# A change to a kernel

A Trainium2 kernel in Tile for eight cores. Each change is traced through the code before it is run; then its result is given, and at the end why.

## The inputs

From the reference program:

~~~python
D_MODEL = 1024
BATCH = 1
SEQ = 1024
DEPTH = 1
HEAD_DIM = 64
N_HEADS_A = 8
N_HEADS_B = 4
N_HEADS_MEM = 4
W_A = N_HEADS_A * HEAD_DIM
W_B = N_HEADS_B * HEAD_DIM
W_M = N_HEADS_MEM * HEAD_DIM
MIX_WIDTH = W_A + W_B + W_M
DILATED_PATTERNS = ((128, 1), (512, 4), (2048, 16))
N_IDX_HEADS = 8
IDX_DIM = 64
TOPK_MAX = 256
N_MEM = 256
Q_BLOCK = 128
RMS_EPS = 1e-6
SPLIT_SIZES = (W_A, W_A, W_A, W_B, HEAD_DIM, HEAD_DIM, W_M, MIX_WIDTH,
               N_IDX_HEADS * IDX_DIM, IDX_DIM, N_IDX_HEADS)
IN_COLS = W_A * 3 + W_B + 2 * HEAD_DIM + W_M + MIX_WIDTH + N_IDX_HEADS * IDX_DIM + IDX_DIM + N_IDX_HEADS
kernel_name = "hybrid_dilated_dsa_memory_block"
_drawn_inputs = setup_float32
def setup_float32(seed: int = 0) -> dict:
    key = jax.random.key(0)
    ks = jax.random.split(key, 8)
    f32 = jnp.float32
    x = jax.random.normal(ks[0], (BATCH, SEQ, D_MODEL), f32)
    mem = jax.random.normal(ks[1], (BATCH, N_MEM, D_MODEL), f32)
    g_in = 1.0 + 0.01 * jax.random.normal(ks[2], (DEPTH, D_MODEL), f32)
    g_mem = 1.0 + 0.01 * jax.random.normal(ks[3], (DEPTH, D_MODEL), f32)
    w_in = jax.random.normal(ks[4], (DEPTH, D_MODEL, IN_COLS), f32) * (D_MODEL ** -0.5)
    w_mem_kv = jax.random.normal(ks[5], (DEPTH, D_MODEL, 2 * W_M), f32) * (D_MODEL ** -0.5)
    w_out = jax.random.normal(ks[6], (DEPTH, MIX_WIDTH, D_MODEL), f32) * (MIX_WIDTH ** -0.5)
    g_final = 1.0 + 0.01 * jax.random.normal(ks[7], (D_MODEL,), f32)
    return {"x": x, "mem": mem, "g_in": g_in, "g_mem": g_mem, "w_in": w_in,
            "w_mem_kv": w_mem_kv, "w_out": w_out, "g_final": g_final}
def setup_float32(seed=0):
    import zlib
    import numpy as np
    out = dict(_drawn_inputs(seed))
    spreads = {}
    factors = {'g_in': 4.214, 'g_mem': 8.0, 'g_final': 5.722}
    for name, (base, spread) in spreads.items():
        noise = np.random.default_rng([zlib.crc32(name.encode()), seed]).standard_normal(out[name].shape)
        drawn = base * np.exp(spread * noise) if base else spread * noise
        out[name] = __import__('jax').numpy.asarray(drawn.astype(out[name].dtype))
    for name, factor in factors.items():
        out[name] = (out[name] * factor).astype(out[name].dtype)
    return out
def setup_inputs():
    return {k: jnp.asarray(v).astype(jnp.bfloat16) for k, v in setup_float32(0).items()}
~~~

## The kernel

This version passes the check below.

~~~python
from contextlib import ExitStack
import numpy as np
import concourse.bass as bass
from concourse import mybir
from concourse.replica_groups import get_cc_xor_peer_info
BF = mybir.dt.bfloat16
FH = mybir.dt.float16
F32 = mybir.dt.float32
AF = mybir.ActivationFunctionType
OP = mybir.AluOpType
AX = mybir.AxisListType
GROUPS = [list(range(8))]
T = 1024
NIT = 6
NEG = -60000.0
def input_shard_spec():
    ax = ("core_a", "core_b", "hbm")
    return {"x": (None, ax, None), "mem": (None, ax, None)}
def _toeplitz():
    q = np.arange(128)[:, None]
    u = np.arange(1024)[None, :]
    d = q - u + 896
    m = ((d >= 0) & (d <= 128)).astype(int) + ((d >= 0) & (d <= 512) & (d % 4 == 0)) + ((d >= 0) & (d % 16 == 0))
    return np.where(m > 0, np.log(np.maximum(m, 1)), NEG).astype(np.float16)
def kernel(tc, ins, outs):
    nc = tc.nc
    x, mem, w, wkv, wo = ins["x"][0], ins["mem"][0], ins["w_in"][0], ins["w_mem_kv"][0], ins["w_out"][0]
    gin, gmem, gfin = ins["g_in"], ins["g_mem"], ins["g_final"]
    pid = nc.sync.partition_id()
    c_id = nc.inline_tensor(np.eye(128, dtype=np.float16), name="c_id")
    c_T = nc.inline_tensor(_toeplitz(), name="c_T")
    kr = np.stack([np.ones(T), np.arange(T)]).astype(np.float16)
    c_kr = nc.inline_tensor(kr, name="c_kr")
    qb = np.zeros((2, 4, 128), np.float16)
    for h in range(4):
        qb[1, h] = 2.0 ** (-2 * (h + 1))
    c_qb = nc.inline_tensor(qb, name="c_qb")
    qa = np.zeros((8, 2, T), np.float16)
    for h in range(8):
        qa[h, 1] = 2.0 ** (-(h + 1))
    c_qa = nc.inline_tensor(qa, name="c_qa")
    tk = (np.arange(8)[:, None] * 128 + np.arange(128)[None]).astype(np.float32)[:, :, None]
    c_tok = nc.inline_tensor(tk, name="c_tok")
    n = np.arange(T)[:, None] + 1.0
    cn = np.where(n > 256, 1.0 / np.sqrt(np.maximum(n - 256, 1.0)), 1e15) * 1.001
    w3 = (cn + 1.001 / 16) * 3.0 ** -(np.arange(NIT + 1) + 1.0)[None]
    tab = np.concatenate([w3[:, :NIT], w3[:, 1:] - w3[:, :NIT], 2 * w3[:, 1:] - w3[:, :NIT], w3[:, :1] - cn, 2 * w3[:, :1] - cn, cn,
                          np.tile(np.arange(8.0)[None], (T, 1))], 1)
    c_w3 = nc.inline_tensor(tab.astype(np.float32).reshape(8, 128, -1), name="c_w3")
    with (
        tc.sbuf_pool(name="sb", bufs=1) as sb,
        tc.sbuf_pool(name="wk", bufs=3) as wk,
        tc.psum_pool(name="pbig", bufs=2) as pbig,
        tc.psum_pool(name="psm", bufs=4) as psm,
        ExitStack() as es,
    ):
        def big(dt=F32):
            return pbig.tile([128, 1024], dt, name="big")
        def small(shape=(128, 512), dt=F32):
            return psm.tile(list(shape), dt, name="small")
        def mm(out, lhsT, rhs, start, stop):
            nc.tensor.matmul(out, lhsT=lhsT, rhs=rhs, start=start, stop=stop)
        def after(load, inst):
            tc.add_manual_dep(load.ins, inst.ins.name,
                              mybir.DependencyInfo(mybir.DependencyClass.Sync, mybir.DependencyReason.DATA),
                              reason="later load")
        ET = mybir.EngineType
        wr = w.rearrange("(k p) c -> p k c", p=128)
        xo = sb.tile([128, 1024], BF, name="xo")
        ident = sb.tile([128, 128], FH, name="ident")
        g16 = sb.tile([16, 128], BF, name="g16")
        wI = sb.tile([128, 8, 584], BF, name="wI")
        mo = sb.tile([32, 1024], BF, name="mo")
        tok = sb.tile([128, 1], F32, name="tok")
        w3t = sb.tile([128, 3 * NIT + 11], F32, name="w3t")
        wB = sb.tile([128, 8, 384], BF, name="wB")
        wA = sb.tile([128, 8, 4, 64], BF, name="wA")
        wM = sb.tile([128, 8, 256], BF, name="wM")
        wKV = sb.tile([128, 8, 512], BF, name="wKV")
        tmask = sb.tile([128, 1024], FH, name="tmask")
        wG = sb.tile([128, 8, 512], BF, name="wG")
        woT = sb.tile([128, 8, 1024], BF, name="woT")
        gf = sb.tile([128, 1024], BF, name="gf")
        gf32 = sb.tile([128, 1024], BF, name="gf32")
        kA = sb.tile([66, 1024], FH, name="kA")
        kB = sb.tile([66, 1024], FH, name="kB")
        qA = sb.tile([66, 1024], FH, name="qA")
        qB = sb.tile([66, 4, 128], FH, name="qB")
        recv1 = sb.tile([128, 8, 128], FH, name="recv1")
        hAll = sb.tile([128, 8, 8, 128], FH, name="hAll")
        recv3 = sb.tile([128, 8, 322], FH, name="recv3")
        rA = sb.tile([128, 8, 64], FH, name="rA")
        yall = [sb.tile([128, 8, 256], BF, name=f"yall{c}") for c in range(4)]
        nhalf = sb.tile([128, 1], F32, name="nhalf")
        nc.gpsimd.memset(nhalf[:], -0.5)
        half = sb.tile([128, 1], F32, name="half")
        nc.gpsimd.memset(half[:], 0.5)
        for c, t in enumerate(yall):
            (nc.vector if c < 3 else nc.gpsimd).memset(t[:, 1:8, :], 0.0)
        es.enter_context(tc.manual_schedule(engines={ET.PE, ET.Activation, ET.DVE, ET.Pool, ET.SP}))
        cc = es.enter_context(tc.collective(
            replica_groups=GROUPS, sems=8,
            shared_outs=[recv1[:], hAll[:], recv3[:], rA[:]] + [t[:] for t in yall]))
        sem = cc.sems
        ld = nc.sync.dma_start
        ld(out=xo[:], in_=x)
        ld(out=ident[:], in_=c_id[:])
        ld(out=g16[0:8, :], in_=gin[0].rearrange("(k p) -> k p", p=128))
        ld(out=g16[8:16, :], in_=gmem[0].rearrange("(k p) -> k p", p=128))
        ld(out=wI[:], in_=wr[:, :, 3200:3784])
        ld(out=tok[:], in_=c_tok[bass.ds(pid, 1), :, :].rearrange("a p b -> (a p) b"))
        ld(out=w3t[:], in_=c_w3[bass.ds(pid, 1), :, :].rearrange("a p b -> (a p) b"))
        ld(out=mo[:], in_=mem)
        ld(out=wB[:], in_=wr[:, :, 1536:1920])
        ld(out=kA[64:66, :], in_=c_kr[:])
        ld(out=kB[64:66, :], in_=c_kr[:])
        ld(out=qA[64:66, :], in_=c_qa[bass.ds(pid, 1), :, :].rearrange("a p b -> (a p) b"))
        ld(out=qB[64:66, :, :], in_=c_qb[:])
        gp = small()
        mm(gp[:, 0:16], g16[:], ident[0:16, 0:16], True, True)
        g32 = sb.tile([128, 2, 8], F32, name="g32")
        def norm_stats(src, n, name):
            junk = sb.tile([n, 1024], BF, name=name + "_j")
            ss = sb.tile([n, 2], F32, name=name + "_ss")
            nc.scalar.activation(junk[:, 0:512], src[:, 0:512], AF.Square, accum_out=ss[:, 0:1])
            nc.vector.tensor_tensor_reduce(out=junk[:, 512:1024], in0=src[:, 512:1024], in1=src[:, 512:1024], scale=1.0,
                                           scalar=1024 * 1e-6, op0=OP.mult, op1=OP.add, accum_out=ss[:, 1:2])
            return ss
        def norm_scale(ss, n, name):
            ms = sb.tile([n, 1], F32, name=name + "_ms")
            nc.vector.tensor_scalar(out=ms[:], in0=ss[:, 0:1], scalar1=ss[:, 1:2], scalar2=1.0 / 1024, op0=OP.add, op1=OP.mult)
            r = sb.tile([n, 1], F32, name=name + "_r")
            nc.gpsimd.tensor_tensor(out=r[:], in0=ms[:], in1=nhalf[0:n, :], op=OP.pow)
            return r
        def scale_rows(src, r, n, name):
            xn = sb.tile([n, 1024], FH, name=name + "_xn")
            for hs in (slice(0, 512), slice(512, 1024)):
                nc.vector.tensor_scalar(out=xn[:, hs], in0=src[:, hs], scalar1=r[:, 0:1], scalar2=None, op0=OP.mult)
            return xn
        def norm_T(src, xn, n, gsel, name):
            hT = sb.tile([128, 8, n], FH, name=name + "_hT")
            pts = [small((128, 4, n), FH), small((128, 2, n), FH), small((128, 2, n), FH)]
            for i, (pt, k0) in enumerate(zip(pts, (0, 4, 6))):
                m = 4 if i == 0 else 2
                for k in range(m):
                    nc.tensor.transpose(pt[:, k, :], xn[:, (k0 + k) * 128:(k0 + k + 1) * 128], ident[0:n, 0:n])
            for pt, k0, m in ((pts[0], 0, 4), (pts[2], 6, 2)):
                nc.vector.tensor_tensor(out=hT[:, k0:k0 + m, :], in0=pt[:],
                                        in1=g32[:, gsel, k0:k0 + m].unsqueeze(2).to_broadcast([128, m, n]), op=OP.mult)
            for k in range(2):
                nc.scalar.activation(hT[:, 4 + k, :], pts[1][:, k, :], AF.Copy, scale=g32[:, gsel, 4 + k:5 + k])
            return hT
        sx = norm_stats(xo, 128, "x")
        rx = norm_scale(sx, 128, "x")
        nc.vector.tensor_copy(g32[:].rearrange("p a b -> p (a b)"), gp[:, 0:16])
        io = sb.tile([128, 1024], F32, name="io")
        nc.gpsimd.iota(io[:], pattern=[[1, 1024]], base=0, channel_multiplier=0, allow_small_or_imprecise_dtypes=True)
        vA = sb.tile([128, 8, 65], FH, name="vA")
        nc.gpsimd.memset(vA[:, :, 64:65], 2.0)
        vM = sb.tile([128, 4, 2, 65], FH, name="vM")
        nc.gpsimd.memset(vM[:, :, :, 64:65], 2.0)
        send3 = sb.tile([128, 322], FH, name="send3")
        nc.gpsimd.memset(send3[64:128, 0:128], 0.0)
        nc.gpsimd.memset(send3[:, 192:194], 2.0)
        hT = norm_T(xo, scale_rows(xo, rx, 128, "x"), 128, 0, "x")
        send1 = sb.tile([128, 128], FH, name="send1")
        ps = small()
        for k in range(8):
            for a in range(2):
                mm(ps[a * 64:a * 64 + 64, 0:128], wI[:, k, 512:576], hT[:, k, :], k == 0, k == 7)
        nc.scalar.copy(send1[:], ps[:, 0:128])
        inc = cc.remote_dma_broadcast_einops(recv1[:], send1[:], remote_sem=sem[0], repeat="R p f -> S p R f")
        cc.wait_inc(sem[0], inc, acquire=[recv1[:]])
        inc = cc.remote_dma_broadcast_einops(hAll[:], hT[:], remote_sem=sem[1], repeat="R p k f -> S p R k f")
        cc.wait_inc(sem[1], inc, acquire=[hAll[:]])
        ps = small()
        for k in range(8):
            mm(ps[:, 0:8], hT[:, k, :], wI[:, k, 576:584], k == 0, k == 7)
        wIs = sb.tile([128, 8], F32, name="wIs")
        nc.vector.tensor_copy(wIs[:], ps[:, 0:8])
        diag = sb.tile([128, 8, 128], FH, name="diag")
        for h in range(8):
            nc.vector.tensor_scalar(out=diag[:, h, :], in0=ident[:], scalar1=wIs[:, h:h + 1], scalar2=None, op0=OP.mult)
        caus = sb.tile([128, 1024], F32, name="caus")
        nc.vector.tensor_scalar(out=caus[:], in0=io[:], scalar1=tok[:, 0:1], scalar2=-1e30, op0=OP.is_gt, op1=OP.mult)
        smm = norm_stats(mo, 32, "m")
        qI = sb.tile([128, 4, 128], FH, name="qI")
        for t in range(4):
            ps = small()
            for k in range(8):
                mm(ps[:, 0:128], wI[:, k, t * 128:(t + 1) * 128], hT[:, k, :], k == 0, k == 7)
            evq = nc.scalar.activation(qI[:, t, :], ps[:, 0:128], AF.Copy, scale=0.125)
        first = ld(out=wKV[:], in_=wkv.rearrange("(k p) c -> p k c", p=128))
        after(first, evq)
        for i, off in enumerate((0, 512, 1024, 2176)):
            ld(out=wA[:, :, i, :], in_=wr[:, :, bass.ds(pid * 64 + off, 64)])
        ld(out=wG[:], in_=wr[:, :, 2688:3200])
        ld(out=wM[:], in_=wr[:, :, 1920:2176])
        ld(out=tmask[:], in_=c_T[:])
        score = [small(), small()]
        rls = {}
        def relu(eng, out, src):
            if eng == "A":
                nc.scalar.activation(out, src, AF.Relu)
            else:
                nc.vector.tensor_scalar(out=out, in0=src, scalar1=0.0, scalar2=None, op0=OP.max)
        def lgt(t):
            pr, c = t // 2, t % 2
            rl = wk.tile([128, 1024], FH, name="rl")
            if t % 3 < 2:
                lg = big()
                pieces = [lg[:, 0:512], lg[:, 512:1024]]
            else:
                pieces = [small()[:], small()[:]]
            for a in range(2):
                mm(pieces[a], qI[a * 64:a * 64 + 64, pr, :], recv1[a * 64:a * 64 + 64, c * 4:(c + 1) * 4, :], True, True)
            if t % 3 < 2:
                relu("AD"[t % 3], rl[:], lg[:])
            else:
                for a in range(2):
                    relu("AD"[a], rl[:, a * 512:(a + 1) * 512], pieces[a])
            rls[t] = rl
        def acc(t):
            pr, c = t // 2, t % 2
            for a in range(2):
                h = pr * 2 + a
                mm(score[c][:], diag[:, h, :], rls[t][:, a * 512:(a + 1) * 512], h == 0, h == 7)
        for t in range(10):
            if t < 8:
                lgt(t)
            if t >= 2:
                acc(t - 2)
            if t == 5:
                rm = norm_scale(smm, 32, "m")
        ssq = sb.tile([128, 2], F32, name="ssq")
        ssb = sb.tile([128, 1024], F32, name="ssb")
        jd = sb.tile([128, 1024], BF, name="jd")
        ja = sb.tile([128, 1024], BF, name="ja")
        for c in range(2):
            cs, ds = slice(c * 512, (c + 1) * 512), slice(512 - c * 512, 1024 - c * 512)
            nc.vector.tensor_tensor(out=ssb[:, cs], in0=score[c][:], in1=caus[:, cs], op=OP.add)
            nc.scalar.activation(ja[:, ds], score[1 - c][:], AF.Square, accum_out=ssq[:, c:c + 1])
        sq = sb.tile([128, 1], F32, name="sq")
        nc.vector.tensor_tensor(out=sq[:], in0=ssq[:, 0:1], in1=ssq[:, 1:2], op=OP.add)
        rt = sb.tile([128, 1], F32, name="rt")
        nc.gpsimd.tensor_tensor(out=rt[:], in0=sq[:], in1=half[:], op=OP.pow)
        wt = sb.tile([128, 3 * NIT + 3], F32, name="wt")
        nc.vector.tensor_scalar(out=wt[:], in0=w3t[:, 0:3 * NIT + 3], scalar1=rt[:, 0:1], scalar2=None, op0=OP.mult)
        sect = {"p1": wt[:, 3 * NIT:3 * NIT + 1], "p2": wt[:, 3 * NIT + 1:3 * NIT + 2]}
        sh = wt[:, 3 * NIT + 2:3 * NIT + 3]
        ssp = sb.tile([128, 1024], F32, name="ssp")
        def count(i):
            c2 = wk.tile([128, 1], F32, name="c2")
            nc.scalar.activation(ja[:], ssb[:], AF.Sign, bias=sect["p2"], scale=-1.0, accum_out=c2[:])
            c1 = wk.tile([128, 1], F32, name="c1")
            nc.vector.tensor_scalar(out=jd[:], in0=ssb[:], scalar1=sect["p1"], scalar2=None, op0=OP.is_ge, op1=OP.add, accum_out=c1[:])
            sect["c"] = c1, c2
        def narrow(i):
            (c1, c2), p1, wi = sect["c"], sect["p1"], wt[:, i:i + 1]
            q1 = wk.tile([128, 1], F32, name="q1")
            q2 = wk.tile([128, 1], F32, name="q2")
            if i < NIT - 1:
                nc.vector.tensor_tensor(out=q2[:], in0=p1, in1=wt[:, 2 * NIT + i:2 * NIT + i + 1], op=OP.add)
                nc.vector.tensor_tensor(out=q1[:], in0=p1, in1=wt[:, NIT + i:NIT + i + 1], op=OP.add)
            else:
                nc.vector.tensor_tensor(out=q2[:], in0=p1, in1=sh, op=OP.add)
                nc.vector.tensor_scalar(out=q1[:], in0=p1, scalar1=wi, scalar2=sh, op0=OP.subtract, op1=OP.add)
            a1 = wk.tile([128, 1], F32, name="a1")
            nc.vector.tensor_scalar(out=a1[:], in0=c1[:], scalar1=255.5, scalar2=wi, op0=OP.is_ge, op1=OP.mult)
            a2 = wk.tile([128, 1], F32, name="a2")
            nc.vector.tensor_scalar(out=a2[:], in0=c2[:], scalar1=512.5, scalar2=wi, op0=OP.is_le, op1=OP.mult)
            n1 = wk.tile([128, 1], F32, name="n1")
            n2 = wk.tile([128, 1], F32, name="n2")
            nc.vector.scalar_tensor_tensor(out=n2[:], in0=a1[:], scalar=a2[:, 0:1], in1=q2[:], op0=OP.add, op1=OP.add)
            nc.vector.scalar_tensor_tensor(out=n1[:], in0=a1[:], scalar=a2[:, 0:1], in1=q1[:], op0=OP.add, op1=OP.add)
            sect["p1"], sect["p2"] = n1[:, 0:1], n2[:, 0:1]
        mn = scale_rows(mo, rm, 32, "m")
        count(0)
        ps = small()
        for k in range(8):
            mm(ps[0:64, 0:128], wB[:, k, 256:320], hT[:, k, :], k == 0, k == 7)
        for k in range(8):
            mm(ps[:, 128:192], hT[:, k, :], wB[:, k, 320:384], k == 0, k == 7)
        nc.scalar.copy(send3[0:64, 0:128], ps[0:64, 0:128])
        nc.scalar.copy(send3[:, 128:192], ps[:, 128:192])
        ps = small()
        for t in range(2):
            for k in range(8):
                mm(ps[:, t * 128:(t + 1) * 128], wB[:, k, t * 128:(t + 1) * 128], hT[:, k, :], k == 0, k == 7)
        dv = qB[0:64, :, :].rearrange("p (t a) f -> p t a f", a=2)
        for a in range(2):
            nc.scalar.activation(dv[:, :, a, :], ps[a * 64:a * 64 + 64, 0:256].rearrange("p (t f) -> p t f", t=2), AF.Copy, scale=0.125)
        mT = norm_T(mo, mn, 32, 1, "m")
        ps = small()
        for j in range(4):
            for k in range(8):
                mm(ps[:, j * 32:(j + 1) * 32], wKV[:, k, j * 128:(j + 1) * 128], mT[:, k, :], k == 0, k == 7)
        ev3 = nc.scalar.copy(send3[:, 194:322], ps[:, 0:128])
        after(ld(out=woT[:], in_=wo.rearrange("(k p) c -> p k c", p=128)), ev3)
        ld(out=gf[:], in_=gfin[:].unsqueeze(0).to_broadcast([128, 1024]))
        inc = cc.remote_dma_broadcast_einops(recv3[:], send3[:], remote_sem=sem[2], repeat="R p f -> S p R f")
        cc.wait_inc(sem[2], inc, acquire=[recv3[:]])
        nc.gpsimd.tensor_scalar(out=ssp[:], in0=ssb[:], scalar1=sh, scalar2=None, op0=OP.add)
        gA = sb.tile([128, 8, 64], FH, name="gA")
        gs = sb.tile([128, 512], FH, name="gs")
        qM = sb.tile([128, 2, 128], FH, name="qM")
        vMT = sb.tile([128, 2, 256], FH, name="vMT")
        nc.gpsimd.tensor_copy(kB[0:64, :].rearrange("p (r f) -> p r f", r=8), recv3[0:64, :, 0:128])
        nc.gpsimd.tensor_copy(vMT[:].rearrange("p t (r f) -> p t r f", r=8), recv3[:, :, 258:322].rearrange("p r (t f) -> p t r f", t=2))
        wqk = wA[:].rearrange("p k a c -> p k (a c)")
        def f_qk(c):
            ps = small()
            for k in range(8):
                mm(ps[:], wqk[:, k, 0:128], hAll[:, c * 4:(c + 1) * 4, k, :], k == 0, k == 7)
            nc.scalar.activation(qA[0:64, c * 512:(c + 1) * 512], ps[0:64, :], AF.Copy, scale=0.125)
            nc.scalar.copy(kA[0:64, c * 512:(c + 1) * 512], ps[64:128, :])
        def silu2(dst, t, g):
            nc.gpsimd.tensor_tensor(out=t[:], in0=t[:], in1=g[:], op=OP.mult)
            nc.gpsimd.tensor_tensor(out=dst, in0=t[:], in1=g[:], op=OP.add)
        def f_v(c):
            ps = small((128, 4, 128))
            for b in range(4):
                for k in range(8):
                    mm(ps[:, b, :], hAll[:, c * 4 + b, k, :], wqk[:, k, 128:256], k == 0, k == 7)
            t1 = wk.tile([128, 4, 64], FH, name="th2")
            t2 = wk.tile([128, 4, 64], FH, name="th3")
            nc.scalar.copy(vA[:, c * 4:(c + 1) * 4, 0:64], ps[:, :, 0:64])
            nc.scalar.activation(t1[:], ps[:, :, 64:128], AF.Tanh, scale=0.5)
            nc.scalar.copy(t2[:], ps[:, :, 64:128])
            silu2(gA[:, c * 4:(c + 1) * 4, :], t1, t2)
        def f_gate():
            ps = small()
            for k in range(8):
                mm(ps[:], hT[:, k, :], wG[:, k, :], k == 0, k == 7)
            t1 = sb.tile([128, 512], FH, name="th1")
            t2 = sb.tile([128, 512], FH, name="th4")
            nc.scalar.activation(t1[:], ps[:], AF.Tanh, scale=0.5)
            nc.scalar.copy(t2[:], ps[:])
            silu2(gs[:], t1, t2)
        def f_m():
            ps = small()
            for t in range(2):
                for k in range(8):
                    mm(ps[:, t * 128:(t + 1) * 128], wM[:, k, t * 128:(t + 1) * 128], hT[:, k, :], k == 0, k == 7)
            nc.scalar.activation(qM[:].rearrange("p t f -> p (t f)"), ps[:, 0:256], AF.Copy, scale=0.125)
            pt = small((128, 4, 128), FH)
            for t in range(2):
                for b in range(2):
                    nc.tensor.transpose(pt[:, t * 2 + b, :], vMT[:, t, b * 128:(b + 1) * 128], ident[:])
            for b in range(2):
                nc.scalar.copy(vM[:, :, b, 0:64].rearrange("p (t a) f -> p t a f", a=2),
                               pt[:, :, :].rearrange("p (t b) (a f) -> p t b a f", b=2, a=2)[:, :, b])
        oBM = sb.tile([128, 512], FH, name="oBM")
        oA = sb.tile([128, 8, 64], FH, name="oA")
        seq = [("A", i) for i in range(8)] + [("M", 0)] + [("B", i) for i in range(4)]
        st = {}
        ON_DVE = (4, 6, 8, 10)
        def u_S(j):
            kind, i = seq[j]
            S = big()
            P = wk.tile([128, 1024], FH, name="P")
            if kind == "M":
                for h in range(4):
                    hp = slice((h % 2) * 64, (h % 2) * 64 + 64)
                    co = 194 + (h // 2) * 32
                    mm(S[:, (h // 2) * 256 + (h % 2) * 512:(h // 2) * 256 + (h % 2) * 512 + 256], qM[hp, h // 2, :], recv3[hp, :, co:co + 32], True, True)
                nm = wk.tile([128, 4], F32, name="nm4")
                nc.vector.tensor_reduce(out=nm[:], in_=S[:].rearrange("p (h m) -> p h m", h=4), axis=AX.X, op=OP.max, negate=True)
                for s in range(4):
                    nc.scalar.activation(P[:, s * 256:(s + 1) * 256], S[:, s * 256:(s + 1) * 256], AF.Exp, bias=nm[:, s:s + 1], scale=1.0)
                nb = 8
            else:
                if kind == "A":
                    q, kk, nb, mask = qA[:, i * 128:(i + 1) * 128], kA, i + 1, tmask[:, 1024 - (i + 1) * 128:1024]
                else:
                    q, kk, nb, mask = qB[:, i, :], kB, 8, sel[:]
                n = nb * 128
                for c0 in range(0, n, 512):
                    c1 = min(n, c0 + 512)
                    mm(S[:, c0:c1], q, kk[:, c0:c1], True, True)
                nm = wk.tile([128, 1], F32, name="nm")
                sm = wk.tile([128, 1024], F32, name="sm")
                nc.vector.tensor_tensor_reduce(out=sm[:, 0:n], in0=S[:, 0:n], in1=mask, scale=-1.0, scalar=3e38,
                                               op0=OP.add, op1=OP.min, accum_out=nm[:])
                for c0 in range(0, n, 512 if j == len(seq) - 1 else 1024):
                    c1 = min(n, c0 + (512 if j == len(seq) - 1 else 1024))
                    nc.scalar.activation(P[:, c0:c1], sm[:, c0:c1], AF.Exp, bias=nm[:, 0:1], scale=-1.0)
            st[j] = (P, nb)
        def u_T(j):
            P, nb = st[j]
            if j >= len(seq) - 2:
                pt = big(FH)[:].rearrange("p (b f) -> p b f", b=8)
            else:
                pt = small((128, 8, 128), FH)[:]
            for b in range(nb):
                nc.tensor.transpose(pt[:, b, :], P[:, b * 128:(b + 1) * 128], ident[:])
            PT = wk.tile([128, 8, 128], FH, name="PT")
            if j == len(seq) - 1:
                nc.vector.tensor_copy(PT[:, 0:4, :], pt[:, 0:4, :])
                nc.vector.tensor_copy(PT[:, 4:8, :], pt[:, 4:8, :])
            elif j in ON_DVE:
                nc.vector.tensor_copy(PT[:, 0:nb, :], pt[:, 0:nb, :])
            else:
                nc.scalar.copy(PT[:, 0:nb, :], pt[:, 0:nb, :])
            st[j] = (PT, nb)
        Os = {}
        def u_PV(j):
            kind, i = seq[j]
            PT, nb = st[j]
            grp = 2 if kind == "B" else 4 if kind == "A" else 1
            ng = 2 if kind == "B" else 4
            if i % grp == 0:
                O = small((128, ng, 65))
                Os[0] = O
            O = Os[0]
            if kind == "M":
                for s in range(4):
                    h = (s % 2) * 2 + s // 2
                    for b in range(2):
                        mm(O[:, h, :], PT[:, s * 2 + b, :], vM[:, h, b, :], b == 0, b == 1)
            else:
                for b in range(nb):
                    v = vA[:, b, :] if kind == "A" else recv3[:, b, 128:193]
                    mm(O[:, i % grp, :], PT[:, b, :], v, b == 0, b == nb - 1)
            if i % grp == grp - 1:
                if kind == "A":
                    gate, dst = gA[:, i - 3:i + 1, :], oA[:, i - 3:i + 1, :]
                else:
                    o = 256 if kind == "M" else (i - 1) * 64
                    gate = gs[:, o:o + ng * 64].rearrange("p (h f) -> p h f", h=ng)
                    dst = oBM[:, o:o + ng * 64].rearrange("p (h f) -> p h f", h=ng)
                pend.append((kind, ng, O, gate, dst))
        pend = []
        def flush():
            while pend:
                kind, ng, O, gate, dst = pend.pop()
                rl = wk.tile([128, ng, 1], F32, name="rl_")
                nc.vector.reciprocal(rl[:], O[:, :, 64:65])
                on = wk.tile([128, ng, 64], FH, name="on")
                nc.vector.tensor_tensor(out=on[:], in0=O[:, :, 0:64], in1=rl[:].to_broadcast([128, ng, 64]), op=OP.mult)
                (nc.vector if kind == "B" else nc.gpsimd).tensor_tensor(out=dst, in0=on[:], in1=gate, op=OP.mult)
        def step(j):
            if j < len(seq):
                u_S(j)
            if j >= 2:
                u_T(j - 2)
            flush()
            if j >= 3:
                u_PV(j - 3)
        narrow(0)
        count(1)
        f_qk(0)
        narrow(1)
        count(2)
        f_qk(1)
        narrow(2)
        count(3)
        f_v(0)
        narrow(3)
        count(4)
        f_v(1)
        step(0)
        narrow(4)
        count(5)
        step(1)
        f_gate()
        narrow(5)
        lo, hi = sect["p1"], sect["p2"]
        below = sb.tile([128, 1024], F32, name="below")
        nlt = sb.tile([128, 1], F32, name="nlt")
        nc.scalar.activation(ja[:], ssp[:], AF.Sign, bias=hi, scale=-1.0, accum_out=nlt[:])
        nc.vector.scalar_tensor_tensor(out=below[:], in0=ssp[:], scalar=hi, in1=ssp[:], op0=OP.is_lt, op1=OP.mult)
        step(2)
        top = sb.tile([128, 8], F32, name="top")
        nc.vector.max(out=top[:], in_=below[:])
        f_m()
        step(3)
        rk = sb.tile([128, 1], F32, name="rk")
        nc.vector.tensor_scalar(out=rk[:], in0=nlt[:], scalar1=0.5, scalar2=-257.0, op0=OP.mult, op1=OP.add)
        oh = sb.tile([128, 8], F32, name="oh")
        th = sb.tile([128, 1], F32, name="th")
        nc.vector.scalar_tensor_tensor(out=oh[:], in0=w3t[:, 3 * NIT + 3:3 * NIT + 11], scalar=rk[:, 0:1], in1=top[:], op0=OP.is_equal, op1=OP.mult, accum_out=th[:])
        step(4)
        nc.vector.tensor_tensor(out=th[:], in0=th[:], in1=lo, op=OP.max)
        sel = sb.tile([128, 1024], FH, name="sel")
        nc.vector.tensor_scalar(out=sel[:], in0=ssp[:], scalar1=th[:, 0:1], scalar2=NEG, op0=OP.is_lt, op1=OP.mult)
        for j in range(5, 12):
            step(j)
            if j == 10:
                flush()
                inc = cc.remote_dma_broadcast_einops(rA[:], oA[:], remote_sem=sem[3], rearrange="R p S f -> S p R f")
                cc.wait_inc(sem[3], inc, acquire=[rA[:]])
        nc.gpsimd.tensor_scalar(out=gf32[:], in0=gf[:], scalar1=32.0, scalar2=None, op0=OP.mult)
        step(12)
        oT = sb.tile([128, 8, 128], FH, name="oT")
        y = [small(), small()]
        def tr(dst, src, n):
            pt = big(FH)[:].rearrange("p (b f) -> p b f", b=8)
            for j in range(n):
                nc.tensor.transpose(pt[:, j, :], src[:, j * 128:(j + 1) * 128], ident[:])
            nc.scalar.copy(dst, pt[:, 0:n, :])
        def ym(j, c, stop=False):
            mm(y[c][:], oT[:, j, :], woT[:, j, c * 512:(c + 1) * 512], False, stop)
        for c in range(2):
            mm(y[c][:], ident[:], xo[:, c * 512:(c + 1) * 512], True, False)
        u_T(11)
        flush()
        u_PV(10)
        tr(oT[:, 6:8, :], oBM[:, 256:512], 2)
        for j in (6, 7):
            for c in range(2):
                ym(j, c)
        flush()
        u_T(12)
        tr(oT[:, 0:4, :], rA[:].rearrange("p r f -> p (r f)"), 4)
        u_PV(11)
        tr(oT[:, 4:5, :], oBM[:, 0:128], 1)
        u_PV(12)
        for j in (0, 1, 2, 3, 4):
            for c in range(2):
                ym(j, c)
        flush()
        tr(oT[:, 5:6, :], oBM[:, 128:256], 1)
        ssy = sb.tile([128, 2], F32, name="ssy")
        jy = sb.tile([128, 1024], BF, name="jy")
        for c in range(2):
            cs = slice(c * 512, (c + 1) * 512)
            ym(5, c, stop=True)
            nc.scalar.activation(jy[:, cs], y[c][:], AF.Square, accum_out=ssy[:, c:c + 1])
        msy = sb.tile([128, 1], F32, name="msy")
        nc.vector.tensor_scalar(out=msy[:], in0=ssy[:, 0:1], scalar1=ssy[:, 1:2], scalar2=1024 * 1e-6, op0=OP.add, op1=OP.add)
        ry = sb.tile([128, 1], F32, name="ry")
        nc.gpsimd.tensor_tensor(out=ry[:], in0=msy[:], in1=nhalf[:], op=OP.pow)
        yo = [sb.tile([128, 256], BF, name=f"yo{c}") for c in range(4)]
        for c in range(4):
            cs = slice(c * 256, (c + 1) * 256)
            nc.vector.scalar_tensor_tensor(out=yo[c][:], in0=y[c // 2][:, (c % 2) * 256:(c % 2) * 256 + 256], scalar=ry[:, 0:1], in1=gf32[:, cs], op0=OP.mult, op1=OP.mult)
        for arm in tc.SwitchCoreId([ET.Pool], n=128):
            rank = arm.logical % 8
            base = arm.logical - rank
            if rank:
                peer = get_cc_xor_peer_info(arm.logical, rank, node_id_4=arm.node_id_4)
                for c in range(4):
                    cc.remote_dma(yall[c][:, rank, :], yo[c][:], remote_sem=sem[4 + c], pid=peer.peer_pid,
                                  routing_id=peer.peer_routing_id, dma_engine_mask=peer.peer_dma_mask)
            else:
                cc.wait_entry_barrier(synchronizes=[t[:] for t in yall])
                tot = 0
                for r in range(1, 8):
                    tot += bin(get_cc_xor_peer_info(base + r, r, node_id_4=arm.node_id_4).peer_dma_mask).count("1")
                for c in range(4):
                    cc.wait_inc(sem[4 + c], tot, acquire=[yall[c][:]])
        ov = outs[0][0].rearrange("(r p) c -> p r c", p=128)
        for c in range(4):
            ld(out=ov[:, 0, c * 256:(c + 1) * 256], in_=yo[c][:])
        for c in range(4):
            ld(out=ov[:, 1:8, c * 256:(c + 1) * 256], in_=yall[c][:, 1:8, :])
~~~

## The check

Each version is built for the chip and then run in the instruction-level simulator with its race detector on. The run must end, and the outputs must be finite and agree with the reference within bounds. A version can fail by a data race, a semaphore race, a deadlock, NaN or inf, wrong values, a read of memory that it has not written, or a refusal by the build. The simulator fills memory that was never written with NaN and refuses most reads of bytes that still belong to an earlier tile. Tile gives a tile its slot at its first write; tiles of one tag take their slots in the order in which the code first writes them, while other ready work may be reordered; a deadlock over slots is found when the kernel is built.

## Change 1, to the kernel above

~~~diff
--- before.py
+++ after.py
@@ -81,11 +81,10 @@
         wG = sb.tile([128, 8, 512], BF, name="wG")
         woT = sb.tile([128, 8, 1024], BF, name="woT")
         gf = sb.tile([128, 1024], BF, name="gf")
-        gf32 = sb.tile([128, 1024], BF, name="gf32")
-        kA = sb.tile([66, 1024], FH, name="kA")
-        kB = sb.tile([66, 1024], FH, name="kB")
-        qA = sb.tile([66, 1024], FH, name="qA")
-        qB = sb.tile([66, 4, 128], FH, name="qB")
+        kA = sb.tile([128, 1024], FH, name="kA")
+        kB = sb.tile([128, 1024], FH, name="kB")
+        qA = sb.tile([128, 1024], FH, name="qA")
+        qB = sb.tile([128, 4, 128], FH, name="qB")
         recv1 = sb.tile([128, 8, 128], FH, name="recv1")
         hAll = sb.tile([128, 8, 8, 128], FH, name="hAll")
         recv3 = sb.tile([128, 8, 322], FH, name="recv3")
@@ -112,10 +111,6 @@
         ld(out=w3t[:], in_=c_w3[bass.ds(pid, 1), :, :].rearrange("a p b -> (a p) b"))
         ld(out=mo[:], in_=mem)
         ld(out=wB[:], in_=wr[:, :, 1536:1920])
-        ld(out=kA[64:66, :], in_=c_kr[:])
-        ld(out=kB[64:66, :], in_=c_kr[:])
-        ld(out=qA[64:66, :], in_=c_qa[bass.ds(pid, 1), :, :].rearrange("a p b -> (a p) b"))
-        ld(out=qB[64:66, :, :], in_=c_qb[:])
         gp = small()
         mm(gp[:, 0:16], g16[:], ident[0:16, 0:16], True, True)
         g32 = sb.tile([128, 2, 8], F32, name="g32")
@@ -163,6 +158,12 @@
         nc.gpsimd.memset(send3[64:128, 0:128], 0.0)
         nc.gpsimd.memset(send3[:, 192:194], 2.0)
         hT = norm_T(xo, scale_rows(xo, rx, 128, "x"), 128, 0, "x")
+        for t in (kA[64:128, :], kB[64:128, :], qA[64:128, :], qB[64:128, :, :]):
+            nc.vector.memset(t, 0.0)
+        ld(out=kA[64:66, :], in_=c_kr[:])
+        ld(out=kB[64:66, :], in_=c_kr[:])
+        ld(out=qA[64:66, :], in_=c_qa[bass.ds(pid, 1), :, :].rearrange("a p b -> (a p) b"))
+        ld(out=qB[64:66, :, :], in_=c_qb[:])
         send1 = sb.tile([128, 128], FH, name="send1")
         ps = small()
         for k in range(8):
@@ -274,7 +275,7 @@
             nc.vector.scalar_tensor_tensor(out=n2[:], in0=a1[:], scalar=a2[:, 0:1], in1=q2[:], op0=OP.add, op1=OP.add)
             nc.vector.scalar_tensor_tensor(out=n1[:], in0=a1[:], scalar=a2[:, 0:1], in1=q1[:], op0=OP.add, op1=OP.add)
             sect["p1"], sect["p2"] = n1[:, 0:1], n2[:, 0:1]
-        mn = scale_rows(mo, rm, 32, "m")
+        nc.gpsimd.tensor_scalar(out=ssp[:], in0=ssb[:], scalar1=sh, scalar2=None, op0=OP.add)
         count(0)
         ps = small()
         for k in range(8):
@@ -290,23 +291,23 @@
         dv = qB[0:64, :, :].rearrange("p (t a) f -> p t a f", a=2)
         for a in range(2):
             nc.scalar.activation(dv[:, :, a, :], ps[a * 64:a * 64 + 64, 0:256].rearrange("p (t f) -> p t f", t=2), AF.Copy, scale=0.125)
-        mT = norm_T(mo, mn, 32, 1, "m")
-        ps = small()
-        for j in range(4):
-            for k in range(8):
-                mm(ps[:, j * 32:(j + 1) * 32], wKV[:, k, j * 128:(j + 1) * 128], mT[:, k, :], k == 0, k == 7)
-        ev3 = nc.scalar.copy(send3[:, 194:322], ps[:, 0:128])
-        after(ld(out=woT[:], in_=wo.rearrange("(k p) c -> p k c", p=128)), ev3)
-        ld(out=gf[:], in_=gfin[:].unsqueeze(0).to_broadcast([128, 1024]))
-        inc = cc.remote_dma_broadcast_einops(recv3[:], send3[:], remote_sem=sem[2], repeat="R p f -> S p R f")
-        cc.wait_inc(sem[2], inc, acquire=[recv3[:]])
-        nc.gpsimd.tensor_scalar(out=ssp[:], in0=ssb[:], scalar1=sh, scalar2=None, op0=OP.add)
+        def f_kv():
+            mT = norm_T(mo, scale_rows(mo, rm, 32, "m"), 32, 1, "m")
+            ps = small()
+            for j in range(4):
+                for k in range(8):
+                    mm(ps[:, j * 32:(j + 1) * 32], wKV[:, k, j * 128:(j + 1) * 128], mT[:, k, :], k == 0, k == 7)
+            ev3 = nc.scalar.copy(send3[:, 194:322], ps[:, 0:128])
+            after(ld(out=woT[:], in_=wo.rearrange("(k p) c -> p k c", p=128)), ev3)
+            ld(out=gf[:], in_=gfin[:].unsqueeze(0).to_broadcast([128, 1024]))
+            inc = cc.remote_dma_broadcast_einops(recv3[:], send3[:], remote_sem=sem[2], repeat="R p f -> S p R f")
+            cc.wait_inc(sem[2], inc, acquire=[recv3[:]])
+            nc.gpsimd.tensor_copy(kB[0:64, :].rearrange("p (r f) -> p r f", r=8), recv3[0:64, :, 0:128])
+            nc.gpsimd.tensor_copy(vMT[:].rearrange("p t (r f) -> p t r f", r=8), recv3[:, :, 258:322].rearrange("p r (t f) -> p t r f", t=2))
         gA = sb.tile([128, 8, 64], FH, name="gA")
         gs = sb.tile([128, 512], FH, name="gs")
         qM = sb.tile([128, 2, 128], FH, name="qM")
         vMT = sb.tile([128, 2, 256], FH, name="vMT")
-        nc.gpsimd.tensor_copy(kB[0:64, :].rearrange("p (r f) -> p r f", r=8), recv3[0:64, :, 0:128])
-        nc.gpsimd.tensor_copy(vMT[:].rearrange("p t (r f) -> p t r f", r=8), recv3[:, :, 258:322].rearrange("p r (t f) -> p t r f", t=2))
         wqk = wA[:].rearrange("p k a c -> p k (a c)")
         def f_qk(c):
             ps = small()
@@ -455,15 +456,15 @@
         f_qk(1)
         narrow(2)
         count(3)
-        f_v(0)
+        f_kv()
         narrow(3)
         count(4)
-        f_v(1)
+        f_v(0)
         step(0)
         narrow(4)
         count(5)
+        f_v(1)
         step(1)
-        f_gate()
         narrow(5)
         lo, hi = sect["p1"], sect["p2"]
         below = sb.tile([128, 1024], F32, name="below")
@@ -471,6 +472,7 @@
         nc.scalar.activation(ja[:], ssp[:], AF.Sign, bias=hi, scale=-1.0, accum_out=nlt[:])
         nc.vector.scalar_tensor_tensor(out=below[:], in0=ssp[:], scalar=hi, in1=ssp[:], op0=OP.is_lt, op1=OP.mult)
         step(2)
+        f_gate()
         top = sb.tile([128, 8], F32, name="top")
         nc.vector.max(out=top[:], in_=below[:])
         f_m()
@@ -490,7 +492,6 @@
                 flush()
                 inc = cc.remote_dma_broadcast_einops(rA[:], oA[:], remote_sem=sem[3], rearrange="R p S f -> S p R f")
                 cc.wait_inc(sem[3], inc, acquire=[rA[:]])
-        nc.gpsimd.tensor_scalar(out=gf32[:], in0=gf[:], scalar1=32.0, scalar2=None, op0=OP.mult)
         step(12)
         oT = sb.tile([128, 8, 128], FH, name="oT")
         y = [small(), small()]
@@ -506,35 +507,40 @@
         u_T(11)
         flush()
         u_PV(10)
+        flush()
         tr(oT[:, 6:8, :], oBM[:, 256:512], 2)
+        u_T(12)
         for j in (6, 7):
             for c in range(2):
                 ym(j, c)
-        flush()
-        u_T(12)
+        u_PV(11)
         tr(oT[:, 0:4, :], rA[:].rearrange("p r f -> p (r f)"), 4)
-        u_PV(11)
-        tr(oT[:, 4:5, :], oBM[:, 0:128], 1)
         u_PV(12)
-        for j in (0, 1, 2, 3, 4):
+        for j in (0, 1):
             for c in range(2):
                 ym(j, c)
         flush()
+        tr(oT[:, 4:5, :], oBM[:, 0:128], 1)
+        for j in (2, 3):
+            for c in range(2):
+                ym(j, c)
         tr(oT[:, 5:6, :], oBM[:, 128:256], 1)
+        for c in range(2):
+            ym(4, c)
         ssy = sb.tile([128, 2], F32, name="ssy")
         jy = sb.tile([128, 1024], BF, name="jy")
         for c in range(2):
             cs = slice(c * 512, (c + 1) * 512)
             ym(5, c, stop=True)
-            nc.scalar.activation(jy[:, cs], y[c][:], AF.Square, accum_out=ssy[:, c:c + 1])
+            nc.scalar.activation(jy[:, cs], y[c][:], AF.Square, scale=1.0 / 32, accum_out=ssy[:, c:c + 1])
         msy = sb.tile([128, 1], F32, name="msy")
-        nc.vector.tensor_scalar(out=msy[:], in0=ssy[:, 0:1], scalar1=ssy[:, 1:2], scalar2=1024 * 1e-6, op0=OP.add, op1=OP.add)
+        nc.vector.tensor_scalar(out=msy[:], in0=ssy[:, 0:1], scalar1=ssy[:, 1:2], scalar2=1e-6, op0=OP.add, op1=OP.add)
         ry = sb.tile([128, 1], F32, name="ry")
         nc.gpsimd.tensor_tensor(out=ry[:], in0=msy[:], in1=nhalf[:], op=OP.pow)
         yo = [sb.tile([128, 256], BF, name=f"yo{c}") for c in range(4)]
         for c in range(4):
             cs = slice(c * 256, (c + 1) * 256)
-            nc.vector.scalar_tensor_tensor(out=yo[c][:], in0=y[c // 2][:, (c % 2) * 256:(c % 2) * 256 + 256], scalar=ry[:, 0:1], in1=gf32[:, cs], op0=OP.mult, op1=OP.mult)
+            nc.vector.scalar_tensor_tensor(out=yo[c][:], in0=y[c // 2][:, (c % 2) * 256:(c % 2) * 256 + 256], scalar=ry[:, 0:1], in1=gf[:, cs], op0=OP.mult, op1=OP.mult)
         for arm in tc.SwitchCoreId([ET.Pool], n=128):
             rank = arm.logical % 8
             base = arm.logical - rank
~~~

### Trace

**Step 1. The hunks.**
- Tiles: `gf32` goes. `kA`, `kB`, `qA`, `qB` grow from 66 to 128 partitions with the same free size.
- The four `ld` calls into rows 64:66 leave the early load list. After `hT` four `nc.vector.memset` calls zero rows 64:128, and the loads follow.
- `mn = scale_rows(...)` leaves its place before `count(0)`. The Pool add that writes `ssp` takes that place.
- The memory projection, the loads of `woT` and `gf`, the `sem[2]` broadcast and its wait, and the Pool copies into `kB` and `vMT` become `f_kv()`.
- Calls: `f_kv` sits after `count(3)`, `f_v(0)` after `count(4)`, `f_v(1)` after `count(5)`, `f_gate` after `step(2)`.
- The `gf32` scaling goes.
- Tail: `flush`, `u_T(12)`, `u_PV(11)`, the `tr` calls and the `ym` calls change order.
- Final norm: `scale=1.0 / 32`, `scalar2=1e-6`, `gf` in place of `gf32`.

**Step 2. Contraction over 128 rows.** `mm(S[:, c0:c1], q, kk[:, c0:c1], True, True)` now reads 128 partitions of both operands. Are rows 66 to 127 always written? The memsets cover 64:128 over every column, `qB[64:128, :, :]` included. The loads then replace rows 64 and 65. Rows 0:64 come from `f_qk` for `qA` and `kA`, from the `dv` activations for `qB`, and from the Pool copy for `kB`. The added products are zero times zero, so the scores keep their values.

**Step 3. Memset against load.** Both write rows 64:66, on DVE and on a DMA. Program order is memset, then `ld`; Tile tracks that write-after-write and makes the SP load wait. Could the wait close a circle? The memsets follow `norm_T` for x, which needs `xo`, `ident` and `g16`, all loaded earlier on SP. The next SP load is `wKV`, itself tied to `evq`, and nothing before `evq` needs it: `qI` uses `wI` and `hT`. No cycle. The start partition is 64, dim 0 steps one row, and fp16 memset into SBUF is an ordinary Vector write.

**Step 4. The early `ssp`.** `in0=ssb[:], scalar1=sh`: `ssb` is complete after the two DVE adds over `c`, and `sh` is a column of `wt`, written by DVE just before. `ssp` is allocated above `count`. `count` only reads `ssb`, so the Pool read and the DVE read do not conflict. The first readers, the Sign and `below`, come after `narrow(5)`.

**Step 5. Names in `f_kv`.** It uses `vMT`, allocated after the `def` but before the call; `rm`, set at `t == 5`; and `norm_T`, `wKV`, `send3`. `send3` columns 0:192 are filled by the two scalar copies after `count(0)`, the rest of 64:128 and 192:194 by Pool memsets, and 194:322 by `ev3`. So all 322 columns exist before the broadcast. Sends on `sem[2]` and the wait keep one pair, and no other transfer uses `sem[2]`.

**Step 6. Readers of what `f_kv` writes.** `f_m` transposes `vMT` after `step(2)`, later than the call. `recv3` is first read by `u_S(8)` at `step(8)`, and `kB` at `step(9)`. `woT` and `gf` are read only in the tail. Each read follows its writer in the program.

**Step 7. A circle among engines around `count(3)`?** DVE runs the `c1` count, then `xn` for m. PE transposes it into three smalls. DVE drains `pts[0]` and `pts[2]`; ACT, after its Sign for `count(3)`, drains `pts[1]`. PE projects, and ACT copies `ev3`. Then `narrow(3)` on DVE needs `c2`, which ACT finished earlier. Pool blocks on the `sem[2]` arrival, but every core sends before it waits, and no send waits for a `sem[2]` arrival. Pool then runs the `silu2` pairs. ACT's `th2` and `th3` tiles have 3 slots for two calls, so Pool's delay does not hold ACT.

**Step 8. Slots of `small` before the steps.** Four slots. Scores are drained before `sq`. `f_qk` takes one small each, `f_kv` takes four, and `f_v(0)` and `f_v(1)` one each. All are drained by instructions that follow directly, so every reuse waits on an earlier reader. `step(2)` takes one for `u_T(0)`, `f_gate` one, `f_m` two. The first long-lived `O` is opened by `u_PV(0)` in `step(3)`, after all of these. `vA[:, 4:8]` and `gA[:, 4:8]` come from `f_v(1)` before `step(1)`, while `u_PV(4)` runs at `step(7)`. `gs` is first read by the M flush at `step(12)`.

**Step 9. Tail slots.** `step(12)` makes `S` for 12 (big), the `u_T(10)` small and `O` for B0. Then come `y[0]` and `y[1]`. Live smalls: `O`, `y0`, `y1`. The fourth slot is `pt` of 10 at most, drained by DVE. `u_PV(11)` opens the second `O` in that fourth slot, or in the first `O`'s, read by the new `flush()`. Both readers are earlier on DVE.

Bigs follow as `u_T(11)`, `tr(6:8)`, `u_T(12)`, `tr(0:4)`, `tr(4:5)`, `tr(5:6)` in two slots. `u_T(12)` waits for the ACT copy of 11, and `tr(0:4)` for the ACT copy of `tr(6:8)`. `tr(4:5)` waits for either the DVE copies of 12 or an ACT copy, all earlier in order. `PT` for 12 takes the third slot back from 9, whose `u_PV(9)` is past. No circle.

**Step 10. Tail data.** The first new flush writes `oBM[:, 0:128]` (`i=1`, offset 0) before `tr(4:5)`. The flush after `u_PV(12)` writes `oBM[:, 128:256]` (`i=3`, offset 128) before `tr(5:6)`. `tr(6:8)` reads columns 256:512 from the M flush on Pool, queued after the `rA` wait. `ym` runs j = 6, 7, 0, 1, 2, 3, 4, 5: eight, each once per `c`, each after its `oT` slice. Each `y[c]` has its own bank, so the start flags of `O` in other banks do not clear its bits; the Trainium skill's PSUM page limits that clearing to the bank of the output.

**Step 11. Final norm.** Square of y/32 sums to the sum of y² over 1024, the mean. Adding 1e-6 and raising to -0.5 gives 32 times the old `ry`, which replaces the factor in `gf32`. Algebra agrees. The bf16 `gf` is a legal in1 beside one PSUM in0, the one PSUM tensor input that the PSUM page allows. No other reader of `gf32` remains.

**Step 12. Space.** `gf32` frees 2 KiB per partition, and taller tiles cost nothing, since a tile reserves its bytes on all 128 partitions.

**Step 13. Forecast.** No fault was found. The riskiest new access is the 128-row read of `kA`, `kB`, `qA` and `qB`; it is closed by `nc.vector.memset(t, 0.0)` over 64:128 before the loads. The next riskiest is the slot order of the tail, which closes by hand. The version should pass.

Verdict before the run: it passes the check (chance of passing: 88 in 100).

### Result

The version passed the check.

## Why change 1 passed

A near version read memory that it had not written, or went out of bounds:

~~~text
concourse.bass_interp.WorkerFailure: Worker process crashed during simulation: 1 (exit code 1), 2 (exit code 1), 3 (exit code 1), 4 (exit code 1), 5 (exit code 1), 6 (exit code 1), 7 (exit code 1), 8 (exit code 1)
Worker 1 raised RuntimeError: Attempt to read data for sbuf tensor recv3_129 (id: 27) accessed memory that's uninitialized
(The other workers' errors are in this exception's `raised`, and on stderr.)
~~~

From that version to this one:

~~~diff
--- before.py
+++ after.py
@@ -97,6 +97,4 @@
         for c, t in enumerate(yall):
             (nc.vector if c < 3 else nc.gpsimd).memset(t[:, 1:8, :], 0.0)
-        for t in (kA[64:128, :], kB[64:128, :], qA[64:128, :], qB[64:128, :, :]):
-            nc.vector.memset(t, 0.0)
         es.enter_context(tc.manual_schedule(engines={ET.PE, ET.Activation, ET.DVE, ET.Pool, ET.SP}))
         cc = es.enter_context(tc.collective(
@@ -114,8 +112,4 @@
         ld(out=mo[:], in_=mem)
         ld(out=wB[:], in_=wr[:, :, 1536:1920])
-        ld(out=kA[64:66, :], in_=c_kr[:])
-        ld(out=kB[64:66, :], in_=c_kr[:])
-        ld(out=qA[64:66, :], in_=c_qa[bass.ds(pid, 1), :, :].rearrange("a p b -> (a p) b"))
-        ld(out=qB[64:66, :, :], in_=c_qb[:])
         gp = small()
         mm(gp[:, 0:16], g16[:], ident[0:16, 0:16], True, True)
@@ -165,4 +159,10 @@
         nc.gpsimd.memset(send3[:, 192:194], 2.0)
         hT = norm_T(xo, scale_rows(xo, rx, 128, "x"), 128, 0, "x")
+        for t in (kA[64:128, :], kB[64:128, :], qA[64:128, :], qB[64:128, :, :]):
+            nc.vector.memset(t, 0.0)
+        ld(out=kA[64:66, :], in_=c_kr[:])
+        ld(out=kB[64:66, :], in_=c_kr[:])
+        ld(out=qA[64:66, :], in_=c_qa[bass.ds(pid, 1), :, :].rearrange("a p b -> (a p) b"))
+        ld(out=qB[64:66, :, :], in_=c_qb[:])
         send1 = sb.tile([128, 128], FH, name="send1")
         ps = small()
@@ -309,6 +309,4 @@
         qM = sb.tile([128, 2, 128], FH, name="qM")
         vMT = sb.tile([128, 2, 256], FH, name="vMT")
-        nc.gpsimd.tensor_copy(kB[0:64, :].rearrange("p (r f) -> p r f", r=8), recv3[0:64, :, 0:128])
-        nc.gpsimd.tensor_copy(vMT[:].rearrange("p t (r f) -> p t r f", r=8), recv3[:, :, 258:322].rearrange("p r (t f) -> p t r f", t=2))
         wqk = wA[:].rearrange("p k a c -> p k (a c)")
         def f_qk(c):
~~~

The place most open to breaking was the pair of Pool copies that read `recv3`. Once the broadcast moved into `def f_kv():`, its only writer runs when `f_kv()` is called after `count(3)`. Any reader issued earlier finds bytes nobody has written.

The change keeps this right by removing both copies from their place after `vMT = sb.tile(...)` and putting them in `f_kv`, behind `cc.wait_inc(sem[2], inc, acquire=[recv3[:]])`. That call executes nothing itself; it makes this core's later accesses to `recv3` wait for the announced count, and a read earlier in the code is not covered.

The near version still had both copies at the old place. The diff to this version deletes them and adds none, so `f_kv` already held its own pair. The first pair read `recv3` before any broadcast into it had been issued, which fits the message: "sbuf tensor recv3_129 ... accessed memory that's uninitialized". It does not name the instruction; the `kB` copy is likely, being first. The rule comes from the message and the code order. The near version's other differences move memsets and loads of `kA`, `kB`, `qA` and `qB`, none of which touches `recv3`.

On a chip. No chip run of this version is shown, and a pass in the simulator leaves that open.

The trace in hindsight. The decision rested on steps 5 and 6, and step 6 handled the real risk only in part. Step 6 is false in "`recv3` is first read by `u_S(8)` at `step(8)`": the two Pool copies inside `f_kv` read it first, right after the `acquire=`. Those were the reads to order, and step 13 named the 128-row operands as the riskiest access instead.

Step 10 is false in "queued after the `rA` wait": that `wait_inc` puts nothing on Pool; accesses to `rA` wait, and the M flush, which does not touch `rA`, is not held by it.

The pass settles the tail slot order of step 9, at the build, and, for the simulator, the late loads of step 3.

To carry over. When a transfer and its `wait_inc` move into a function called later, list every reader of the received buffer, including plain copies left at the old place, and check that each is issued after the call.
